# A change to a kernel

A Trainium2 kernel in Tile for eight cores. Each change is traced through the code before it is run; then its result is given, and at the end why.

## The inputs

From the reference program:

~~~python
D_MODEL = 1024
BATCH = 1
SEQ = 1024
DEPTH = 1
CHUNK = 64
EPS = 1e-6
SSD_WIDTH = D_MODEL
SSD_HEAD_DIM = 64
SSD_HEADS = SSD_WIDTH // SSD_HEAD_DIM
SSD_GROUPS = 2
SSD_STATE = 128
SSD_CONV = 4
SSD_XBC = SSD_WIDTH + 2 * SSD_GROUPS * SSD_STATE
SC_WIDTH = D_MODEL
SC_GROUPS = 16
SC_CONV = 3
MIX_WIDTH = SSD_WIDTH + SC_WIDTH
IN_SIZES = (SSD_WIDTH, SSD_XBC, SSD_HEADS, SC_WIDTH, SC_WIDTH, SC_WIDTH)
IN_COLS = SSD_WIDTH + SSD_XBC + SSD_HEADS + 3 * SC_WIDTH
FFN_HIDDEN = 2816
FFN_CONV = 3
DT_MIN = 0.001
DT_MAX = 0.1
kernel_name = "hybrid_ssd_shortconv_adaln_block"
_first_inputs = setup_float32
_narrow_inputs = setup_float32
~~~

The reference program's inputs, by name, type and shape, before any split over the cores:

~~~text
x: bfloat16 [1, 1024, 1024]
c: bfloat16 [1, 1024]
w_ada: bfloat16 [1, 1024, 6144]
b_ada: bfloat16 [1, 6144]
norm1_w: bfloat16 [1, 1024]
w_in: bfloat16 [1, 1024, 5648]
ssd_conv_w: bfloat16 [1, 4, 1536]
ssd_conv_b: bfloat16 [1, 1536]
dt_bias: bfloat16 [1, 16]
a_log: bfloat16 [1, 16]
d_skip: bfloat16 [1, 16]
ssd_norm_w: bfloat16 [1, 1024]
sc_conv_w: bfloat16 [1, 3, 1024]
sc_norm_w: bfloat16 [1, 1024]
w_out: bfloat16 [1, 2048, 1024]
norm2_w: bfloat16 [1, 1024]
w_up: bfloat16 [1, 1024, 5632]
ffn_conv_w: bfloat16 [1, 3, 5632]
ffn_conv_b: bfloat16 [1, 5632]
w_down: bfloat16 [1, 2816, 1024]
final_norm_w: bfloat16 [1024]
~~~

## The kernel

This version passes the check below. Parts that the changes do not touch are left out, as marked.

~~~python
# ... lines 1 to 3 stand in the diff
import concourse.bass as bass
from concourse import mybir
from concourse.replica_groups import get_cc_xor_peer_info
BF = mybir.dt.bfloat16
F32 = mybir.dt.float32
AF = mybir.ActivationFunctionType
ALU = mybir.AluOpType
AX = mybir.AxisListType
G8 = [list(range(8))]
# ... lines 13 to 18 stand in the diff
        "c": (None, ALL),
        "w_ada": (None, ALL, None),
        "dt_bias": (None, ALL),
        "a_log": (None, ALL),
        "d_skip": (None, ALL),
        "sc_conv_w": (None, None, ALL),
        "sc_norm_w": (None, ALL),
        "w_down": (None, "hbm", None),
    }
def _consts():
    k = np.arange(128)
    ident = np.eye(128)
# ... lines 31 to 33 left out
    ones = np.ones((128, 128))
# ... lines 35 to 38 left out
        _kernel(tc, ins, outs)
def _kernel(tc, ins, outs):
    nc = tc.nc
    V, S, G, T, SP = nc.vector, nc.scalar, nc.gpsimd, nc.tensor, nc.sync
    POOL = [mybir.EngineType.Pool]
    NL = "natural_log_exp_and_others"
    with ExitStack() as es:
        cp = es.enter_context(tc.sbuf_pool(name="const", bufs=1))
        wp = es.enter_context(tc.sbuf_pool(name="wts", bufs=1))
        md = es.enter_context(tc.sbuf_pool(name="mid", bufs=1))
        wop = es.enter_context(tc.sbuf_pool(name="wout", bufs=1))
# ... lines 50 to 63 stand in the diff
        w_ada = ins["w_ada"][0]
        wa = []
        def load_wa(q):
            t = ep.tile([128, 2048], BF, name=f"wa{q}", tag="wa", bufs=2)
            SP.dma_start(out=t[:], in_=w_ada[:, 2048 * q:2048 * (q + 1)])
            wa.append(t)
        load_wa(0)
# ... lines 71 to 77 stand in the diff
        cm = cp.tile([128, 5, 128], BF, name="cm")
        S.dma_start(out=cm[:], in_=cm_d[:, :].rearrange("p (a f) -> p a f", a=5))
        ident, tri, gt, blk, ones = (cm[:, i, :] for i in range(5))
        for i in range(4):
            load_x(i)
        vr = cp.tile([80, 128], BF, name="vr")
        G.dma_start(out=vr[32:80, :], in_=ins["b_ada"][0].rearrange("(k p) -> k p", p=128))
        for r0, nm in ((0, "norm1_w"), (8, "norm2_w"), (24, "ssd_norm_w")):
            G.dma_start(out=vr[r0:r0 + 8, :], in_=ins[nm][0].rearrange("(k p) -> k p", p=128))
        G.dma_start(out=vr[16:24, :], in_=ins["final_norm_w"][:].rearrange("(k p) -> k p", p=128))
        dtb = cp.tile([128, 2], BF, name="dtb")
        G.dma_start(out=dtb[:], in_=ins["dt_bias"][0:1, :].to_broadcast([128, 2]))
        alg = cp.tile([128, 2], BF, name="alg")
        G.dma_start(out=alg[:], in_=ins["a_log"][0:1, :].to_broadcast([128, 2]))
# ... lines 92 to 104 stand in the diff
        cr = cp.tile([9, 128], BF, name="cr")
        G.dma_start(out=cr[0:4, :], in_=ins["ssd_conv_w"][0][:, bass.ds(gid * 128, 128)])
# ... lines 107 to 117 stand in the diff
        dsk = cp.tile([128, 1], BF, name="dsk")
        for h in range(2):
            SP.dma_start(out=dsk[h * 64:(h + 1) * 64, :], in_=ins["d_skip"][0:1, h:h + 1].to_broadcast([64, 1]))
        mk_np = np.ones((8, 128), np.float32)
        mk_np[0] = 0.0
        mk_d = nc.inline_tensor(mk_np, name="halomask")
        mk = cp.tile([128, 1], F32, name="mk")
        SP.dma_start(out=mk[:], in_=mk_d[bass.ds(pid, 1), :].rearrange("a (p o) -> (a p) o", o=1))
        xo = {}
        for h in range(2):
            t = ep.tile([RH, 1024], BF, name=f"xo{h}")
            SP.dma_start(out=t[2:RH, :], in_=x[bass.ds(pid * 64 + 512 * h, 64), :])
            if h == 0:
                SP.dma_start(out=t[0:2, :], in_=x[bass.ds((pid * 64 + 1022) % 1024, 2), :])
            else:
                SP.dma_start(out=t[0:2, :], in_=x[bass.ds(pid * 64 + 510, 2), :])
# ... lines 134 to 159 stand in the diff
        S.activation(c_e[:], c_t[:], AF.Exp, scale=-1.0)
        V.tensor_scalar(c_e[:], c_e[:], 1.0, None, op0=ALU.add)
        V.reciprocal(c_e[:], c_e[:])
        c_a = cp.tile([128, 1], BF, name="c_a")
        V.tensor_tensor(c_a[:], c_t[:], c_e[:], op=ALU.mult)
        xs_raw = wk.tile([128, 3 + 1024], BF, name="xs_raw")
        bc_raw = wk.tile([64, 3 + 1024], BF, name="bc_raw")
        t_raw = wk.tile([128, 2 + 1024], BF, name="t_raw")
        G.memset(xs_raw[:, 0:3], 0.0)
        G.memset(bc_raw[:, 0:3], 0.0)
        G.memset(t_raw[:, 0:2], 0.0)
        st_f = [wk.tile([128, 128], F32, name=f"st_f{i}") for i in range(2)]
        st_b = [wk.tile([128, 128], BF, name=f"st_b{i}") for i in range(9)]
        G.memset(st_f[0][:], 0.0)
        G.memset(st_b[0][:], 0.0)
        ysx = [wk.tile([128, 8, RH], BF, name=f"ysx{h}") for h in range(2)]
        ycx = [wk.tile([128, 8, RH], BF, name=f"ycx{h}") for h in range(2)]
        G.memset(ysx[0][:, 0, 0:2], 0.0)
        G.memset(ycx[0][:, 0, 0:2], 0.0)
        yrs = [md.tile([128, 8, RH], BF, name=f"yrs{h}") for h in range(2)]
        yrc = [md.tile([128, 8, RH], BF, name=f"yrc{h}") for h in range(2)]
        vp = V.partition_id()
# ... lines 182 to 194 stand in the diff
                cc.wait_inc(cc.sems[0], 16, acquire=[ev[:]])
            every[q0] = ev
        def mod_sum(q0, nq):
            b0, nb = q0 * 16, nq * 16
            sl = mod[:, b0:b0 + nb]
# ... lines 200 to 212 stand in the diff
                for i in range(4):
                    T.transpose(tp[:, i * 128:(i + 1) * 128], xts[h * 4 + i][:, k * 128:(k + 1) * 128], ident)
                o = hT[:, k, h * 512:(h + 1) * 512]
                if k in act_ks:
                    S.activation(o, tp[:], AF.Identity, bias=sh1[:, k:k + 1], scale=a1[:, k:k + 1])
                else:
                    V.tensor_scalar(o, tp[:], a1[:, k:k + 1], sh1[:, k:k + 1], op0=ALU.mult, op1=ALU.add)
        def proj(wt, h, n=128):
            pp = mm_ps([n, 512])
            for k in range(8):
                T.matmul(pp[:], wt[:, k, :], hT[:, k, h * 512:(h + 1) * 512], start=(k == 0), stop=(k == 7))
            return pp
        def conv(raw, wv, bias, ntap, h, out):
            o = h * 512
            if bias is not None:
                V.tensor_scalar(out[:], raw[:, o + ntap - 1:o + ntap - 1 + 512], wv[:, ntap - 1:ntap], bias, op0=ALU.mult, op1=ALU.add)
# ... lines 229 to 235 stand in the diff
                cc.wait_inc(cc.sems[0], 16, acquire=[dst[:]])
        def halo(ext, h):
# ... lines 238 to 244 stand in the diff
            dps = s_ps([128, 4, 2])
            for c in range(4):
                for k in range(8):
                    T.matmul(dps[:, c, :], hT[:, k, h * 512 + c * 128:h * 512 + (c + 1) * 128], w_dt[:, k, :], start=(k == 0), stop=(k == 7))
            v = wk.tile([128, 4, 2], F32, name="v", bufs=2)
            V.tensor_tensor(v[:], dps[:], dtb[:].unsqueeze(1).to_broadcast([128, 4, 2]), op=ALU.add)
            e = wk.tile([128, 4, 2], F32, name="e", bufs=2)
            V.scalar_tensor_tensor(e[:], v[:], -1.0, v[:], op0=ALU.mult, op1=ALU.min)
            S.activation(e[:], e[:], AF.Exp)
            S.activation(e[:], e[:], AF.Ln, bias=1.0)
            D[h]["v"], D[h]["e"] = v, e
        def dt_post(h):
            v, e = D[h]["v"], D[h]["e"]
            dt = wk.tile([128, 4, 2], F32, name="dt", bufs=2)
            V.scalar_tensor_tensor(dt[:], v[:], 0.0, e[:], op0=ALU.max, op1=ALU.add)
            a = wk.tile([128, 4, 2], F32, name="a", bufs=2)
            V.tensor_tensor(a[:], dt[:], aneg[:].unsqueeze(1).to_broadcast([128, 4, 2]), op=ALU.mult)
            ab = wk.tile([128, 4, 2], BF, name="ab", bufs=2)
            V.tensor_copy(ab[:], a[:])
            abc = wk.tile([128, 8, 64], BF, name="abc", bufs=2)
            V.tensor_copy(abc[:], flat(a[:]).unsqueeze(2).to_broadcast([128, 8, 64]))
            ag = wk.tile([128, 8, 128], BF, name="ag", bufs=1)
            for j in range(8):
                V.tensor_scalar(ag[:, j, :], gt, a[:, j // 2, j % 2:j % 2 + 1], None, op0=ALU.mult)
            D[h].update(dt=dt, ab=ab, abc=abc, ag=ag)
        def seg(h):
            ab, abc, ag = D[h]["ab"], D[h]["abc"], D[h]["ag"]
# ... lines 272 to 282 left out
            for hd in range(2):
                sp_ = s_ps([128, 4, 128])
                for c in range(4):
                    T.matmul(sp_[:, c, :], ag[:, 2 * c + hd, :], tri, start=True, stop=True)
                lt = wk.tile([128, 4, 128], BF, name=f"L{hd}", bufs=2)
                S.activation(lt[:], sp_[:], AF.Exp)
                L.append(lt)
            D[h].update(dec=dec, E=E, L=L)
        def bc_proj(h):
            bcp = proj(w_bc, h, 64)
            S.activation(bc_raw[:, 3 + h * 512:3 + (h + 1) * 512], bcp[:], AF.Copy)
        def xs_proj(h):
            xsp = proj(w_xs, h)
# ... lines 296 to 302 stand in the diff
        def bc_send(h):
            bcs = wk.tile([64, 512], BF, name="bcs", bufs=2)
            S.activation(bcs[:], D[h]["bcc"][:], AF.Silu)
            rec = wk.tile([64, 8, 512], BF, name="rec")
            with tc.collective(replica_groups=G8, shared_outs=[rec[:]], sems=1) as cc:
                cc.remote_dma_broadcast_einops(rec[:], bcs[:], remote_sem=cc.sems[0], repeat="R p f -> S p R f")
                cc.wait_inc(cc.sems[0], 16, acquire=[rec[:]])
            D[h]["rec"] = rec
        def bc_select(h):
            BC = wk.tile([128, 2, 512], BF, name="BC", bufs=2)
            q = D[h]["rec"][:].rearrange("p (a b) f -> p a b f", b=4)
            g2 = (vp // 4) * 2
            V.tensor_copy(BC[0:64], q[:, :, bass.ds(g2, 1), :].rearrange("p a b f -> p (a b) f"))
            V.tensor_copy(BC[64:128], q[:, :, bass.ds(g2 + 1, 1), :].rearrange("p a b f -> p (a b) f"))
            D[h]["BC"] = BC
        def xs_silu(h):
            D[h]["xsT"] = xsT = wk.tile([128, 512], BF, name="xsT", bufs=2)
            S.activation(xsT[:], D[h]["xsc"][:], AF.Silu)
        def z_proj(h):
            zp = proj(w_z, h)
            D[h]["zs"] = zs = wk.tile([128, 512], BF, name="zs", bufs=2)
            S.activation(zs[:], zp[:], AF.Silu)
        def xs_trans(h):
            xsT, dt, dec = D[h]["xsT"], D[h]["dt"], D[h]["dec"]
            xp = tp_ps([128, 4, 128])
            for c in range(4):
                T.transpose(xp[:, c, :], xsT[:, c * 128:(c + 1) * 128], ident)
            xdt = wk.tile([128, 8, 64], BF, name="xdt", bufs=2)
            V.tensor_tensor(xdt[:], xp[:].rearrange("p c (h f) -> p (c h) f", h=2),
                            flat(dt[:]).unsqueeze(2).to_broadcast([128, 8, 64]), op=ALU.mult)
            xw = wk.tile([128, 8, 64], BF, name="xw", bufs=2)
            V.tensor_tensor(xw[:], xdt[:], dec[:, 0, :].unsqueeze(2).to_broadcast([128, 8, 64]), op=ALU.mult)
            D[h].update(xdt=xdt, xw=xw)
        def cb(h):
# ... lines 337 to 350 left out
        def ssd(h):
# ... lines 352 to 356 left out
            yd = ps.tile([128, 512], F32, name="yd", tag="yd", bufs=1)
            yo = ps.tile([128, 512], F32, name="yo", tag="yo", bufs=1)
# ... lines 359 to 362 left out
            for c in range(4):
# ... lines 364 to 366 left out
                for hd in range(2):
                    hs = slice(hd * 64, (hd + 1) * 64)
                    V.scalar_tensor_tensor(new[:, hs], old[:, hs], dec[:, 1, 2 * c + hd:2 * c + hd + 1], Sp[:, c, hs], op0=ALU.mult, op1=ALU.add)
                V.tensor_copy(st_b[gc + 1][:], new[:])
                T.matmul(yo[:, cs], st_b[gc][:], BC[:, 1, cs], start=True, stop=True)
            d.update(yd=yd, yo=yo)
        def y_out(h):
            d = D[h]
            y1 = wk.tile([128, 512], BF, name="y1")
            V.scalar_tensor_tensor(y1[:], d["xsT"][:], dskf[:], d["yd"][:], op0=ALU.mult, op1=ALU.add)
# ... lines 377 to 383 stand in the diff
            cp_ = proj(w_sc, h)
            D[h]["csb"] = csb = wk.tile([128, 512], BF, name="csb")
            S.activation(csb[:], cp_[:], AF.Copy)
        def sh_proj(h):
            hp_ = proj(w_sh, h)
            V.tensor_tensor(t_raw[:, 2 + h * 512:2 + (h + 1) * 512], D[h]["csb"][:], hp_[:], op=ALU.mult)
            D[h]["tcv"] = tcv = wk.tile([128, 512], BF, name="tcv")
            conv(t_raw, crc[:, 5:8], None, 3, h, tcv)
        def sb_proj(h):
            sb_ = proj(w_sb, h)
            D[h]["yc"] = yc = wk.tile([128, 512], BF, name="yc", bufs=2)
            V.tensor_tensor(yc[:], D[h]["tcv"][:], sb_[:], op=ALU.mult)
            D[h]["sqc"] = sq = wk.tile([128, 512], BF, name="sqc", bufs=2)
            S.activation(sq[:], yc[:], AF.Square)
# ... lines 398 to 404 stand in the diff
            V.scalar_tensor_tensor(ycx[h][:, :, 2:RH], D[h]["yc"][:].rearrange("p (s f) -> p s f", s=8), crc[:, 8:9],
                                   rb[:].rearrange("p (s f) -> p s f", s=8), op0=ALU.mult, op1=ALU.mult)
# ... lines 407 to 430 stand in the diff
        V.tensor_copy(cbc[:], cbp[:])
        crc = cp.tile([128, 9], F32, name="crc")
# ... lines 433 to 503 stand in the diff
            SP.dma_start(out=t[:], in_=ins["w_down"][0][b0 * 128:(b0 + nb) * 128, :].rearrange("(k p) f -> p k f", p=128))
            for b in range(nb):
                wd[b0 + b] = (t, b)
# ... lines 507 to 519 stand in the diff
            rl = lp.tile([128, 2, RH], F32, name="rl")
            S.activation(rl[:], stp[:], AF.Ln, bias=epst[:], scale=1.0 / 512)
            rg = lp.tile([128, 2, RH], BF, name="rg")
            S.activation(rg[:], rl[:], AF.Exp, scale=-0.5)
            for r in range(8):
                o = yrs[h][:, r, :]
# ... lines 526 to 532 stand in the diff
                    src = yrs[h][:, k, :] if k < 8 else yrc[h][:, k - 8, :]
                    T.matmul(o, wo[k // 2][:, k % 2, db * 128:(db + 1) * 128], src, start=(first and n == 0 and db % 4 == 0), stop=(last and n == len(ks) - 1 and db % 4 == 3))
        def x1_evac(h):
            for db in range(8):
                V.scalar_tensor_tensor(x1[:, db, h, :], wops[h][db // 4][:, db % 4, :], g1[:, db:db + 1], xoT[h][:, db, :], op0=ALU.mult, op1=ALU.add)
            sq2 = lp.tile([128, 8, RH], BF, name="sq2")
            S.activation(sq2[:], x1[:, :, h, :], AF.Square)
# ... lines 540 to 546 stand in the diff
            S.activation(r2[:], sp2[:], AF.Ln, bias=epst[:], scale=1.0 / 1024)
            S.activation(r2[:], r2[:], AF.Exp, scale=-0.5)
            tmp = lp.tile([128, 8, RH], BF, name="tmp2")
            V.tensor_tensor(tmp[:], x1[:, :, h, :], r2[:].unsqueeze(1).to_broadcast([128, 8, RH]), op=ALU.mult)
            for k in range(8):
                V.tensor_scalar(hs[h][:, k, :], tmp[:, k, :], a2[:, k:k + 1], sh2[:, k:k + 1], op0=ALU.mult, op1=ALU.add)
            if h == 0:
                V.tensor_scalar(hs[0][:, :, 0:2], hs[0][:, :, 0:2], mk[:], None, op0=ALU.mult)
        def pair_send(cc, sem, dst, src, acq):
            for arm in tc.SwitchCoreId(POOL, n=128):
                p = get_cc_xor_peer_info(int(arm.logical), 1)
                cc.remote_dma(dst, src, remote_sem=sem, pid=p.peer_pid, routing_id=p.peer_routing_id, dma_engine_mask=p.peer_dma_mask)
                cc.wait_inc(sem, p.peer_dma_mask.bit_count(), acquire=[acq])
        y_stat(0)
        w_out_mm(0, list(range(8, 16)) + list(range(8)), True, True)
# ... lines 562 to 662 stand in the diff
                r = lg % 8
                if r:
                    p = get_cc_xor_peer_info(lg, r)
                    cc.remote_dma(oe[po, r, :], oe[po, 0, :], remote_sem=sem, pid=p.peer_pid, routing_id=p.peer_routing_id, dma_engine_mask=p.peer_dma_mask)
                else:
# ... lines 668 to 675 stand in the diff
~~~

## The check

Each version is built for the chip and then run in the instruction-level simulator with its race detector on. The run must end, and the outputs must be finite and agree with the reference within bounds. A version can fail by a data race, a semaphore race, a deadlock, NaN or inf, wrong values, a read of memory that it has not written, or a refusal by the build. The simulator fills memory that was never written with NaN and refuses most reads of bytes that still belong to an earlier tile. Tile gives a tile its slot at its first write; tiles of one tag take their slots in the order in which the code first writes them, while other ready work may be reordered; a deadlock over slots is found when the kernel is built.

## Change 1, to the kernel above

~~~diff
--- before.py
+++ after.py
@@ -1,3 +1,4 @@
+import itertools
 from contextlib import ExitStack
 import ml_dtypes
 import numpy as np
@@ -13,6 +14,7 @@
 ALL = ("core_a", "core_b", "hbm")
 EPS = 1e-6
 NB = 11
+NWARM = 14
 RH = 66
 def input_shard_spec():
     return {
@@ -50,14 +52,21 @@
         es_early = ExitStack()
         ep = es_early.enter_context(tc.sbuf_pool(name="early", bufs=1))
         wk = es_early.enter_context(tc.sbuf_pool(name="work", bufs=1))
-        es_ps = ExitStack()
-        ps = es_ps.enter_context(tc.psum_pool(name="ps", bufs=1))
+        ps = es.enter_context(tc.psum_pool(name="ps", bufs=1))
         def mm_ps(shape, dt=F32, name="mmp"):
             return ps.tile(shape, dt, name=name, tag="mm", bufs=3)
         def s_ps(shape, dt=F32, name="sp"):
             return ps.tile(shape, dt, name=name, tag="s", bufs=2)
         def tp_ps(shape, name="tpp"):
             return ps.tile(shape, BF, name=name, tag="tp", bufs=1)
+        gates = {}
+        def gated(key, ins_):
+            gates.setdefault(key, []).append(ins_)
+            return ins_
+        def open_gate(key, ins_):
+            for d in gates.pop(key, []):
+                tc.add_manual_dep(d.ins, ins_.ins.name,
+                                  mybir.DependencyInfo(mybir.DependencyClass.Sync, mybir.DependencyReason.DATA), reason="pace loads")
         S.preload_act_table_set(NL)
         c_t = cp.tile([128, 1], BF, name="c_t")
         SP.dma_start(out=c_t[:], in_=ins["c"][0].rearrange("(p o) -> p o", o=1))
@@ -71,7 +80,7 @@
         x = ins["x"][0]
         xts = {}
         def load_x(i):
-            t = ep.tile([128, 1024], BF, name="xt", tag="xt", bufs=4)
+            t = ep.tile([128, 1024], BF, name=f"xt{i}")
             SP.dma_start(out=t[:], in_=x[i * 128:(i + 1) * 128, :])
             xts[i] = t
         cm_d = nc.inline_tensor(_consts(), name="cmat")
@@ -92,13 +101,12 @@
         pid = SP.partition_id()
         gid = G.partition_id()
         win = ins["w_in"][0]
-        def load_win(col, n, name):
+        def load_win(col, n, name, gate=None):
             t = ep.tile([128, 8, n], BF, name=name)
-            SP.dma_start(out=t[:], in_=win[:, bass.ds(pid * n + col, n)].rearrange("(k p) f -> p k f", p=128))
+            d = SP.dma_start(out=t[:], in_=win[:, bass.ds(pid * n + col, n)].rearrange("(k p) f -> p k f", p=128))
+            if gate:
+                gated(gate, d)
             return t
-        w_dt = load_win(2560, 2, "w_dt")
-        w_bc = load_win(2048, 64, "w_bc")
-        w_xs = load_win(1024, 128, "w_xs")
         cb5 = cp.tile([5, 64], BF, name="cb5")
         G.dma_start(out=cb5[0:4, :], in_=ins["ssd_conv_w"][0][:, bass.ds(gid * 64 + 1024, 64)])
         G.dma_start(out=cb5[4:5, :], in_=ins["ssd_conv_b"][0:1, bass.ds(gid * 64 + 1024, 64)])
@@ -107,11 +115,14 @@
         G.dma_start(out=cr[4:5, :], in_=ins["ssd_conv_b"][0:1, bass.ds(gid * 128, 128)])
         G.dma_start(out=cr[5:8, :], in_=ins["sc_conv_w"][0])
         G.dma_start(out=cr[8:9, :], in_=ins["sc_norm_w"][:, :])
+        w_bc = load_win(2048, 64, "w_bc", "mod")
+        w_dt = load_win(2560, 2, "w_dt")
         for i in range(4, 8):
             load_x(i)
+        w_xs = load_win(1024, 128, "w_xs")
         w_z = load_win(0, 128, "w_z")
         w_sc = load_win(3600, 128, "w_sc")
-        w_sh = load_win(4624, 128, "w_sh")
+        w_sh = load_win(4624, 128, "w_sh", "bc0")
         w_sb = load_win(2576, 128, "w_sb")
         load_wa(1)
         load_wa(2)
@@ -134,26 +145,38 @@
             xo[h] = t
         fr = cp.tile([88, 128], BF, name="fr")
         par = pid % 2
+        wo = {}
+        def load_wo(j, gate=None):
+            t = wop.tile([128, 2, 1024], BF, name=f"wo{j}")
+            d = SP.dma_start(out=t[:], in_=ins["w_out"][0][j * 256:(j + 1) * 256, :].rearrange("(k p) f -> p k f", p=128))
+            if gate:
+                gated(gate, d)
+            wo[j] = t
+        load_wo(4)
+        load_wo(5)
+        load_wo(6, "bc1")
+        load_wo(7)
+        load_wo(0)
+        load_wo(1)
         for t in range(4):
             src = ins["ffn_conv_w"][0][t:t + 1, :] if t < 3 else ins["ffn_conv_b"][0:1, :]
             for gv in range(2):
                 SP.dma_start(out=fr[t * 22 + gv * 11:t * 22 + gv * 11 + 11, :],
                              in_=src[:, bass.ds(par * 1408 + gv * 2816, 1408)].rearrange("t (k p) -> (t k) p", p=128))
-        wo = []
-        for j in range(8):
-            t = wop.tile([128, 2, 1024], BF, name=f"wo{j}")
-            jj = (j + 4) % 8
-            SP.dma_start(out=t[:], in_=ins["w_out"][0][jj * 256:(jj + 1) * 256, :].rearrange("(k p) f -> p k f", p=128))
-            wo.append(t)
-        wo = wo[4:] + wo[:4]
+        load_wo(2, "y0")
+        load_wo(3)
         wug, wuv = {}, {}
         wup = ins["w_up"][0]
-        for b0, nb in ((0, 2), (2, 3), (5, 3), (8, 3)):
+        def load_wu(pool, b0, nb, gate=None):
             for dct, off in ((wug, 0), (wuv, 2816)):
-                t = wp.tile([128, 8, nb * 128], BF, name=f"wu{off}_{b0}")
-                SP.dma_start(out=t[:], in_=wup[:, bass.ds(par * 1408 + off + b0 * 128, nb * 128)].rearrange("(k p) f -> p k f", p=128))
+                t = pool.tile([128, 8, nb * 128], BF, name=f"wu{off}_{b0}")
+                d = SP.dma_start(out=t[:], in_=wup[:, bass.ds(par * 1408 + off + b0 * 128, nb * 128)].rearrange("(k p) f -> p k f", p=128))
+                if gate:
+                    gated(gate, d)
                 for b in range(nb):
                     dct[b0 + b] = (t, b)
+        load_wu(wp, 0, 2)
+        load_wu(wp, 2, 3, "y1")
         epst = cp.tile([128, 1], F32, name="epst")
         V.memset(epst[:], EPS)
         c_e = cp.tile([128, 1], F32, name="c_e")
@@ -182,13 +205,17 @@
         mod = cp.tile([128, 48], F32, name="mod")
         mine = {}
         every = {}
+        D = [{}, {}]
+        oe = md.tile([128, 8, 1024], BF, name="oe")
         def mod_mm(q0, nq):
             nb = nq * 16
             pp = s_ps([128, nb])
             for j in range(nb):
                 T.matmul(pp[:, j:j + 1], wa[q0 + j // 16][:, (j % 16) * 128:(j % 16 + 1) * 128], c_a[:], start=True, stop=True)
             m = cp.tile([128, nb], F32, name=f"mine{q0}")
-            V.tensor_copy(m[:], pp[:])
+            d = V.tensor_copy(m[:], pp[:])
+            if q0 == 0:
+                open_gate("mod", d)
             ev = cp.tile([128, 8, nb], F32, name=f"every{q0}")
             with tc.collective(replica_groups=G8, shared_outs=[ev[:]], sems=1) as cc:
                 cc.remote_dma_broadcast_einops(ev[:], m[:], remote_sem=cc.sems[0], repeat="R p f -> S p R f")
@@ -200,13 +227,21 @@
             V.tensor_reduce(sl, every[q0][:].rearrange("p r f -> p f r"), axis=AX.X, op=ALU.add)
             V.tensor_tensor(sl, sl, bada[:, b0:b0 + nb], op=ALU.add)
         hT = ep.tile([128, 8, 1024], BF, name="hT")
-        def x_norm(i):
-            j = wk.tile([128, 1024], BF, name="junk")
-            r = wk.tile([128, 1], F32, name="rsx", bufs=8)
-            S.activation(j[:], xts[i][:], AF.Square, accum_out=r[:])
+        def x_norm(h, dve):
+            r = wk.tile([128, 4], F32, name="rsx", bufs=2)
+            for i in range(4):
+                if i in dve:
+                    j = wk.tile([128, 1024], BF, name="junkv")
+                    V.scalar_tensor_tensor(j[:], xts[h * 4 + i][:], 1.0, xts[h * 4 + i][:], op0=ALU.mult, op1=ALU.mult, accum_out=r[:, i:i + 1])
+                else:
+                    j = wk.tile([128, 1024], BF, name="junk")
+                    S.activation(j[:], xts[h * 4 + i][:], AF.Square, accum_out=r[:, i:i + 1])
             S.activation(r[:], r[:], AF.Ln, bias=epst[:], scale=1.0 / 1024)
             S.activation(r[:], r[:], AF.Exp, scale=-0.5)
-            V.tensor_scalar(xts[i][:], xts[i][:], r[:], None, op0=ALU.mult)
+            D[h]["rsx"] = r
+        def x_scale(h):
+            for i in range(4):
+                V.tensor_scalar(xts[h * 4 + i][:], xts[h * 4 + i][:], D[h]["rsx"][:, i:i + 1], None, op0=ALU.mult)
         def x_trans(h, act_ks):
             for k in range(8):
                 tp = mm_ps([128, 512], BF, name="tpx")
@@ -229,7 +264,8 @@
             else:
                 V.tensor_scalar(out[:], raw[:, o + ntap - 1:o + ntap - 1 + 512], wv[:, ntap - 1:ntap], None, op0=ALU.mult)
             for j in range(ntap - 1):
-                V.scalar_tensor_tensor(out[:], raw[:, o + j:o + j + 512], wv[:, j:j + 1], out[:], op0=ALU.mult, op1=ALU.add)
+                d = V.scalar_tensor_tensor(out[:], raw[:, o + j:o + j + 512], wv[:, j:j + 1], out[:], op0=ALU.mult, op1=ALU.add)
+            return d
         def a2a(src, dst):
             with tc.collective(replica_groups=G8, shared_outs=[dst[:]], sems=1) as cc:
                 cc.remote_dma_broadcast_einops(dst[:], src[:], remote_sem=cc.sems[0], rearrange="R p S f -> S p R f")
@@ -238,7 +274,6 @@
             G.tensor_copy(ext[h][:, 1:8, 0:2], ext[h][:, 0:7, 64:66])
             if h == 1:
                 G.tensor_copy(ext[1][:, 0, 0:2], ext[0][:, 7, 64:66])
-        D = [{}, {}]
         def flat(t):
             return t.rearrange("p c h -> p (c h)")
         def dt_mm(h):
@@ -296,7 +331,7 @@
             S.activation(xs_raw[:, 3 + h * 512:3 + (h + 1) * 512], xsp[:], AF.Copy)
         def bc_conv(h):
             D[h]["bcc"] = bcc = wk.tile([64, 512], BF, name="bcc", bufs=2)
-            conv(bc_raw, cbc, cbc[:, 4:5], 4, h, bcc)
+            open_gate(f"bc{h}", conv(bc_raw, cbc, cbc[:, 4:5], 4, h, bcc))
         def xs_conv(h):
             D[h]["xsc"] = xsc = wk.tile([128, 512], BF, name="xsc", bufs=2)
             conv(xs_raw, crc, crc[:, 4:5], 4, h, xsc)
@@ -377,7 +412,8 @@
             y2 = wk.tile([128, 512], BF, name="y2")
             V.tensor_tensor(y2[:], d["yo"][:], d["E"][:], op=ALU.mult)
             V.tensor_tensor(y1[:], y1[:], y2[:], op=ALU.add)
-            V.tensor_tensor(ysx[h][:, :, 2:RH], y1[:].rearrange("p (s f) -> p s f", s=8), d["zs"][:].rearrange("p (s f) -> p s f", s=8), op=ALU.mult)
+            d_ = V.tensor_tensor(ysx[h][:, :, 2:RH], y1[:].rearrange("p (s f) -> p s f", s=8), d["zs"][:].rearrange("p (s f) -> p s f", s=8), op=ALU.mult)
+            open_gate(f"y{h}", d_)
             halo(ysx, h)
             a2a(ysx[h], yrs[h])
         def sc_proj(h):
@@ -398,7 +434,7 @@
         def sc_norm(h):
             ssp = s_ps([128, 512])
             T.matmul(ssp[:], blk, D[h]["sqc"][:], start=True, stop=True)
-            rr = wk.tile([128, 512], F32, name="rr")
+            rr = wk.tile([128, 512], F32, name="rr", tag="ag")
             S.activation(rr[:], ssp[:], AF.Ln, bias=epst[:], scale=1.0 / 64)
             rb = wk.tile([128, 512], BF, name="rb")
             S.activation(rb[:], rr[:], AF.Exp, scale=-0.5)
@@ -407,24 +443,14 @@
             halo(ycx, h)
             a2a(ycx[h], yrc[h])
         mod_mm(0, 1)
+        wps = mm_ps([128, 512])
+        for _ in range(NWARM):
+            T.matmul(wps[:], ident, cm[:, 0:4, :], start=True, stop=True)
         vec = cp.tile([128, 80], F32, name="vec")
         vps = tp_ps([128, 80])
         T.transpose(vps[:], vr[:], ident[0:80, 0:80])
         V.tensor_copy(vec[:], vps[:])
         n1, n2, fn, sn, bada = vec[:, 0:8], vec[:, 8:16], vec[:, 16:24], vec[:, 24:32], vec[:, 32:80]
-        for i in range(4):
-            x_norm(i)
-        mod_sum(0, 1)
-        a1 = cp.tile([128, 8], F32, name="a1")
-        V.scalar_tensor_tensor(a1[:], mod[:, 8:16], 1.0, n1, op0=ALU.add, op1=ALU.mult)
-        sh1 = mod[:, 0:8]
-        x_trans(0, (1, 3, 5))
-        aneg = cp.tile([128, 2], F32, name="aneg")
-        S.activation(aneg[:], alg[:], AF.Exp)
-        V.tensor_scalar(aneg[:], aneg[:], -1.0, None, op0=ALU.mult)
-        dt_mm(0)
-        bc_proj(0)
-        dt_post(0)
         cbc = cp.tile([64, 5], F32, name="cbc")
         cbp = tp_ps([64, 5])
         T.transpose(cbp[:], cb5[:], ident[0:5, 0:5])
@@ -433,71 +459,86 @@
         crp = tp_ps([128, 9])
         T.transpose(crp[:], cr[:], ident[0:9, 0:9])
         V.tensor_copy(crc[:], crp[:])
+        aneg = cp.tile([128, 2], F32, name="aneg")
+        S.activation(aneg[:], alg[:], AF.Exp)
+        V.tensor_scalar(aneg[:], aneg[:], -1.0, None, op0=ALU.mult)
+        x_norm(0, (1, 3))
+        x_scale(0)
+        mod_sum(0, 1)
+        G.memset(oe[:], 0.0)
+        a1 = cp.tile([128, 8], F32, name="a1")
+        V.scalar_tensor_tensor(a1[:], mod[:, 8:16], 1.0, n1, op0=ALU.add, op1=ALU.mult)
+        sh1 = mod[:, 0:8]
+        x_trans(0, (1, 3, 5))
+        bc_proj(0)
+        dt_mm(0)
         bc_conv(0)
+        x_norm(1, ())
+        S.preload_act_table_set("silu_and_others")
+        bc_send(0)
         xs_proj(0)
+        z_proj(0)
+        dt_post(0)
+        x_scale(1)
+        xs_conv(0)
+        xs_silu(0)
+        x_trans(1, (1, 3, 5, 7))
+        S.preload_act_table_set(NL)
+        sc_proj(0)
+        bc_proj(1)
         seg(0)
-        for i in range(4, 8):
-            x_norm(i)
-        x_trans(1, (1, 3, 5, 7))
         dt_mm(1)
-        bc_proj(1)
+        bc_conv(1)
+        xs_trans(0)
+        sh_proj(0)
+        bc_select(0)
+        cb(0)
+        sb_proj(0)
+        ssd(0)
+        sc_norm(0)
         dt_post(1)
-        xs_conv(0)
-        bc_conv(1)
+        seg(1)
+        S.preload_act_table_set("silu_and_others")
+        bc_send(1)
         xs_proj(1)
-        seg(1)
-        bc_send(0)
-        xs_silu(0)
-        z_proj(0)
-        bc_send(1)
+        z_proj(1)
+        dskf = cp.tile([128, 1], F32, name="dskf")
+        V.tensor_copy(dskf[:], dsk[:])
+        y_out(0)
         xs_conv(1)
         xs_silu(1)
-        z_proj(1)
+        mod_mm(1, 2)
+        sc_proj(1)
         S.preload_act_table_set(NL)
-        mod_mm(1, 2)
-        dskf = cp.tile([128, 1], F32, name="dskf")
-        V.tensor_copy(dskf[:], dsk[:])
-        xs_trans(0)
-        sc_proj(0)
-        bc_select(0)
-        cb(0)
-        sh_proj(0)
-        ssd(0)
-        sb_proj(0)
-        y_out(0)
         xs_trans(1)
-        sc_norm(0)
-        sc_proj(1)
+        sh_proj(1)
+        sb_proj(1)
+        sc_norm(1)
         bc_select(1)
         cb(1)
-        sh_proj(1)
         ssd(1)
+        xoT = []
+        for h in range(2):
+            xop = mm_ps([128, 8, RH], BF, name="xop")
+            for k in range(8):
+                T.transpose(xop[:, k, :], xo[h][:, k * 128:(k + 1) * 128], ident[0:RH, 0:RH])
+            t = md.tile([128, 8, RH], BF, name=f"xoT{h}")
+            S.activation(t[:], xop[:], AF.Copy)
+            xoT.append(t)
+        y_out(1)
         mod_sum(1, 2)
         g1, sh2, g2v = mod[:, 16:24], mod[:, 24:32], mod[:, 40:48]
         a2 = cp.tile([128, 8], F32, name="a2")
         V.scalar_tensor_tensor(a2[:], mod[:, 32:40], 1.0, n2, op0=ALU.add, op1=ALU.mult)
-        y_out(1)
-        sb_proj(1)
-        xoT = []
-        for h in range(2):
-            xop = tp_ps([128, 8, RH])
-            for k in range(8):
-                T.transpose(xop[:, k, :], xo[h][:, k * 128:(k + 1) * 128], ident[0:RH, 0:RH])
-            t = md.tile([128, 8, RH], BF, name=f"xoT{h}")
-            V.tensor_copy(t[:], xop[:])
-            xoT.append(t)
         fcv = cp.tile([128, 4, 22], F32, name="fcv")
-        fp = tp_ps([128, 88])
+        fp = mm_ps([128, 88], BF, name="fp")
         T.transpose(fp[:], fr[:], ident[0:88, 0:88])
-        V.tensor_copy(fcv[:].rearrange("p a f -> p (a f)"), fp[:])
-        sc_norm(1)
-        es_ps.close()
-        ps2 = es.enter_context(tc.psum_pool(name="ps2", bufs=1, reuse_waits="tile"))
-        def u_ps(shape, dt=F32, name="up"):
-            return ps2.tile(shape, dt, name=name, tag="u", bufs=5)
+        S.activation(fcv[:].rearrange("p a f -> p (a f)"), fp[:], AF.Copy)
         es_early.close()
         wdp = es.enter_context(tc.sbuf_pool(name="wdn", bufs=1, reuse_waits="tile"))
         lp = es.enter_context(tc.sbuf_pool(name="late", bufs=1, reuse_waits="tile"))
+        load_wu(wdp, 5, 3)
+        load_wu(wdp, 8, 3)
         wd = {}
         for b0, nb in ((0, 4), (4, 4), (8, 3)):
             t = wdp.tile([128, nb, 1024], BF, name=f"wd{b0}")
@@ -507,13 +548,13 @@
         x1 = lp.tile([128, 8, 2, RH], F32, name="x1")
         hs = [lp.tile([128, 8, RH], BF, name=f"hs{h}") for h in range(2)]
         hp = [lp.tile([128, 8, RH], BF, name=f"hp{h}") for h in range(2)]
-        pt = lp.tile([128, 8, 128], BF, name="pt")
-        pr = lp.tile([128, 8, 128], BF, name="pr")
+        pt = [lp.tile([128, 8, 64], BF, name=f"pt{h}") for h in range(2)]
+        pr = [lp.tile([128, 8, 64], BF, name=f"pr{h}") for h in range(2)]
         wops = [None, None]
         def y_stat(h):
             sq = lp.tile([128, 8, RH], BF, name="sqy")
             V.tensor_tensor(sq[:], yrs[h][:], yrs[h][:], op=ALU.mult)
-            stp = ps2.tile([128, 2, RH], F32, name="stp", tag="st", bufs=1)
+            stp = ps.tile([128, 2, RH], F32, name="stp", tag="tp", bufs=1)
             for g in range(2):
                 for r in range(4):
                     T.matmul(stp[:, g, :], ones, sq[:, g * 4 + r, :], start=(r == 0), stop=(r == 3))
@@ -526,7 +567,7 @@
                 V.scalar_tensor_tensor(o, o, sn[:, r:r + 1], rg[:, r // 4, :], op0=ALU.mult, op1=ALU.mult)
         def w_out_mm(h, ks, first, last):
             if first:
-                wops[h] = [u_ps([128, 4, RH], name="op") for _ in range(2)]
+                wops[h] = [(mm_ps, s_ps)[h]([128, 4, RH], name="op") for _ in range(2)]
             for db in range(8):
                 o = wops[h][db // 4][:, db % 4, :]
                 for n, k in enumerate(ks):
@@ -540,7 +581,7 @@
             D[h]["sq2"] = sq2
         def norm2(h):
             sq2 = D[h]["sq2"]
-            sp2 = ps2.tile([128, RH], F32, name="sp2", tag="st", bufs=1)
+            sp2 = ps.tile([128, RH], F32, name="sp2", tag="tp", bufs=1)
             for k in range(8):
                 T.matmul(sp2[:], ones, sq2[:, k, :], start=(k == 0), stop=(k == 7))
             r2 = lp.tile([128, RH], F32, name="r2")
@@ -562,101 +603,85 @@
         x1_evac(0)
         y_stat(1)
         norm2(0)
-        oe = lp.tile([128, 8, 1024], BF, name="oe")
-        G.memset(oe[:], 0.0)
-        cc = es.enter_context(tc.collective(replica_groups=G8, shared_outs=[hp[0][:], hp[1][:], pr[:], oe[:]], sems=6, alternate_barrier_sems=True))
+        cc = es.enter_context(tc.collective(replica_groups=G8, shared_outs=[hp[0][:], hp[1][:], pr[0][:], pr[1][:], oe[:]], sems=6, alternate_barrier_sems=True))
         pair_send(cc, cc.sems[0], hp[0][:], hs[0][:], hp[0][:])
-        w_out_mm(1, list(range(8)), True, False)
-        w_out_mm(1, list(range(8, 16)), False, True)
+        w_out_mm(1, list(range(8, 16)) + list(range(8)), True, True)
         x1_evac(1)
-        act = lp.tile([128, NB, 4, 64], BF, name="act")
+        act = [lp.tile([128, NB, 2, 64], BF, name=f"act{h}") for h in range(2)]
         ups = {}
-        segs = (hs[0], hp[0], hs[1], hp[1])
-        def up_mm(i, ss):
+        cyc = itertools.cycle(("mm", "yd", "mm", "yo", "mm"))
+        def u_ps(shape, name):
+            tag = next(cyc)
+            return ps.tile(shape, F32, name=name, tag=tag, bufs=3 if tag == "mm" else 1)
+        def up_mm(h, i, ss):
             if 0 in ss:
-                ups[i] = [u_ps([128, 4, RH], name="u") for _ in range(2)]
-            for gv, dct in ((0, wug), (1, wuv)):
-                t, b = dct[i]
-                for s_ in ss:
+                ups[i] = u_ps([128, 2, 2, RH], "u")
+            for s_ in ss:
+                for gv, dct in ((0, wug), (1, wuv)):
+                    t, b = dct[i]
                     for k in range(8):
-                        T.matmul(ups[i][gv][:, s_, :], t[:, k, b * 128:(b + 1) * 128], segs[s_][:, k, :], start=(k == 0), stop=(k == 7))
-        def up_post(i):
+                        T.matmul(ups[i][:, gv, s_, :], t[:, k, b * 128:(b + 1) * 128], (hs, hp)[s_][h][:, k, :], start=(k == 0), stop=(k == 7))
+        def up_post(h, i):
             gvt = []
             for gv in range(2):
                 col = gv * 11 + i
-                u = ups[i][gv]
-                t = lp.tile([128, 4, 64], BF, name=f"cv{gv}", bufs=3)
+                u = ups[i][:, gv]
+                t = lp.tile([128, 2, 64], BF, name=f"cv{gv}", bufs=4)
                 S.activation(t[:], u[:, :, 2:66], AF.Identity, bias=fcv[:, 3, col:col + 1], scale=fcv[:, 2, col:col + 1])
                 V.scalar_tensor_tensor(t[:], u[:, :, 1:65], fcv[:, 1, col:col + 1], t[:], op0=ALU.mult, op1=ALU.add)
                 V.scalar_tensor_tensor(t[:], u[:, :, 0:64], fcv[:, 0, col:col + 1], t[:], op0=ALU.mult, op1=ALU.add)
                 gvt.append(t)
-            D[0][f"gv{i}"] = gvt
-        def up_gate(i):
-            gvt = D[0].pop(f"gv{i}")
+            D[h][f"gv{i}"] = gvt
+        def up_gate(h, i):
+            gvt = D[h].pop(f"gv{i}")
             S.activation(gvt[0][:], gvt[0][:], AF.Silu)
-            V.tensor_tensor(act[:, i, :, :], gvt[0][:], gvt[1][:], op=ALU.mult)
-        up_mm(0, (0, 1))
-        up_mm(1, (0, 1))
-        norm2(1)
-        pair_send(cc, cc.sems[1], hp[1][:], hs[1][:], hp[1][:])
-        up_mm(0, (2,))
-        up_mm(1, (2,))
-        up_mm(0, (3,))
-        up_post(0)
-        up_mm(1, (3,))
-        up_post(1)
-        up_gate(0)
-        for i in range(2, NB):
-            up_mm(i, (0, 1, 2, 3))
-            up_post(i)
-            up_gate(i - 1)
-        up_gate(NB - 1)
-        S.preload_act_table_set(NL)
-        def down_mm(o, db, ss):
+            V.tensor_tensor(act[h][:, i, :, :], gvt[0][:], gvt[1][:], op=ALU.mult)
+        def down_mm(o, db, h, s_):
             for k in range(NB):
                 t, b = wd[k]
-                T.matmul(o, t[:, b, db * 128:(db + 1) * 128], act[:, k, ss, :], start=(k == 0), stop=(k == NB - 1))
-        for q in range(4):
-            dp = u_ps([128, 2, 2, 64], name="dp")
-            for d2 in range(2):
-                down_mm(dp[:, d2], 2 * q + d2, slice(1, 4, 2))
-            S.activation(pt[:, 2 * q:2 * q + 2, :], dp[:].rearrange("p a b f -> p a (b f)"), AF.Copy)
-            if q % 2:
-                pair_send(cc, cc.sems[2 + q // 2], pr[:, 2 * q - 2:2 * q + 2, :], pt[:, 2 * q - 2:2 * q + 2, :], pr[:, 2 * q - 2:2 * q + 2, :])
-        xr = x1
-        prv = pr[:].rearrange("p k (a f) -> p k a f", a=2)
+                T.matmul(o, t[:, b, db * 128:(db + 1) * 128], act[h][:, k, s_, :], start=(k == 0), stop=(k == NB - 1))
+        def down_peer(h):
+            for q in range(2):
+                dp = u_ps([128, 4, 64], "dp")
+                for d4 in range(4):
+                    down_mm(dp[:, d4, :], 4 * q + d4, h, 1)
+                S.activation(pt[h][:, 4 * q:4 * q + 4, :], dp[:], AF.Copy)
+            pair_send(cc, cc.sems[2 + h], pr[h][:], pt[h][:], pr[h][:])
+        down = {}
         out_d = outs[0][0]
-        down = {}
         def fin_mm(h):
-            down[h] = [u_ps([128, 4, 64], name="dn") for _ in range(2)]
+            down[h] = [u_ps([128, 4, 64], "dn") for _ in range(2)]
             for db in range(8):
-                down_mm(down[h][db // 4][:, db % 4, :], db, 2 * h)
-        def fin_xr():
+                down_mm(down[h][db // 4][:, db % 4, :], db, h, 0)
+        def fin_x2(h):
+            x2 = lp.tile([128, 8, 64], F32, name="x2", bufs=2)
+            sq3 = lp.tile([128, 8, 64], BF, name="sq3", bufs=2)
+            xw_ = lp.tile([128, 8, 64], BF, name="xw_", bufs=2)
             for db in range(8):
-                V.scalar_tensor_tensor(xr[:, db, :, 2:RH], prv[:, db, :, :], g2v[:, db:db + 1], x1[:, db, :, 2:RH], op0=ALU.mult, op1=ALU.add)
+                V.scalar_tensor_tensor(x1[:, db, h, 2:RH], pr[h][:, db, :], g2v[:, db:db + 1], x1[:, db, h, 2:RH], op0=ALU.mult, op1=ALU.add)
+            for q in range(2):
+                qs = slice(4 * q, 4 * q + 4)
+                for d4 in range(4):
+                    db = q * 4 + d4
+                    V.scalar_tensor_tensor(x2[:, db, :], down[h][q][:, d4, :], g2v[:, db:db + 1], x1[:, db, h, 2:RH], op0=ALU.mult, op1=ALU.add)
+                S.activation(sq3[:, qs, :], x2[:, qs, :], AF.Square)
+                V.tensor_tensor(xw_[:, qs, :], x2[:, qs, :], fn[:, qs].unsqueeze(2).to_broadcast([128, 4, 64]), op=ALU.mult)
+            D[h].update(sq3=sq3, xw_=xw_)
         def fin_post(h):
             po = slice(64 * h, 64 * h + 64)
-            fps = ps2.tile([128, 1], F32, name="fps", tag="fp", bufs=1)
-            otp = ps2.tile([128, 8, 128], BF, name="otp", tag="ot", bufs=1)
-            for hf in range(2):
-                x2 = lp.tile([128, 4, 64], F32, name="x2", bufs=2)
-                for d4 in range(4):
-                    db = hf * 4 + d4
-                    V.scalar_tensor_tensor(x2[:, d4, :], down[h][hf][:, d4, :], g2v[:, db:db + 1], xr[:, db, h, 2:RH], op0=ALU.mult, op1=ALU.add)
-                sq3 = lp.tile([128, 4, 64], BF, name="sq3", bufs=2)
-                S.activation(sq3[:], x2[:], AF.Square)
-                xw_ = lp.tile([128, 4, 64], BF, name="xw_", bufs=2)
-                V.tensor_tensor(xw_[:], x2[:], fn[:, hf * 4:hf * 4 + 4].unsqueeze(2).to_broadcast([128, 4, 64]), op=ALU.mult)
-                for d4 in range(4):
-                    db = hf * 4 + d4
-                    T.matmul(fps[po, :], sq3[:, d4, :], ones[:, 0:1], start=(db == 0), stop=(db == 7))
-                for d4 in range(4):
-                    db = hf * 4 + d4
-                    T.transpose(otp[po, db, :], xw_[:, d4, :], ident)
+            fps = ps.tile([128, 1], F32, name="fps", tag="s", bufs=2)
+            otp = ps.tile([128, 8, 128], BF, name="otp", tag="tp", bufs=1)
+            sq3, xw_ = D[h]["sq3"], D[h]["xw_"]
+            for db in range(8):
+                T.matmul(fps[po, :], sq3[:, db, :], ones[:, 0:1], start=(db == 0), stop=(db == 7))
+            for db in range(8):
+                T.transpose(otp[po, db, :], xw_[:, db, :], ident)
             rf = lp.tile([128, 1], F32, name="rf", bufs=2)
             S.activation(rf[po, :], fps[po, :], AF.Ln, bias=epst[po, :], scale=1.0 / 1024)
             S.activation(rf[po, :], rf[po, :], AF.Exp, scale=-0.5)
             V.tensor_scalar(oe[po, 0, :], otp[po].rearrange("p a f -> p (a f)"), rf[po, :], None, op0=ALU.mult)
+        def fin_out(h):
+            po = slice(64 * h, 64 * h + 64)
             sem = cc.sems[4 + h]
             for arm in tc.SwitchCoreId(POOL, n=128):
                 lg = int(arm.logical)
@@ -668,8 +693,40 @@
                     n = sum(get_cc_xor_peer_info(lg + q, q).peer_dma_mask.bit_count() for q in range(1, 8))
                     cc.wait_inc(sem, n, acquire=[oe[po, 1:8, :]])
             SP.dma_start(out=out_d[512 * h:512 * (h + 1), :].rearrange("(r i) d -> i r d", r=8), in_=oe[po, :, :])
+        S.preload_act_table_set(NL)
+        NPRE = 3
+        for i in range(NPRE):
+            up_mm(0, i, (0,))
+        norm2(1)
+        pair_send(cc, cc.sems[1], hp[1][:], hs[1][:], hp[1][:])
+        S.preload_act_table_set("silu_and_others")
+        for i in range(NB):
+            up_mm(0, i, (1,) if i < NPRE else (0, 1))
+            up_post(0, i)
+            if i:
+                up_gate(0, i - 1)
+        up_mm(1, 0, (0,))
+        up_gate(0, NB - 1)
+        up_mm(1, 0, (1,))
+        down_peer(0)
+        up_post(1, 0)
         fin_mm(0)
-        fin_xr()
+        up_mm(1, 1, (0, 1))
+        up_post(1, 1)
+        S.preload_act_table_set(NL)
+        fin_x2(0)
+        fin_post(0)
+        fin_out(0)
+        S.preload_act_table_set("silu_and_others")
+        up_gate(1, 0)
+        for i in range(2, NB):
+            up_mm(1, i, (0, 1))
+            up_post(1, i)
+            up_gate(1, i - 1)
+        up_gate(1, NB - 1)
+        S.preload_act_table_set(NL)
+        down_peer(1)
         fin_mm(1)
-        fin_post(0)
+        fin_x2(1)
         fin_post(1)
+        fin_out(1)
~~~

### Trace

1. The hunks in order.
 - Import of `itertools`; constant `NWARM = 14`.
 - `ps` moves to `es`; helpers `gated` and `open_gate`.
 - `xt` becomes eight tiles.
 - `load_win` takes gates; the weight loads are reordered.
 - `load_wo` and `load_wu` with gates; `wu` blocks 5 and 8 go to `wdp`.
 - `D` and `oe` move up, `oe` into `md`; a gate opens in `mod_mm`.
 - `x_norm` works per half with some DVE sums; `x_scale` is new.
 - `conv` returns its last instruction; `bc_conv` and `y_out` open gates.
 - `rr` takes tag "ag"; 14 warm matmuls write `wps`.
 - The front-end calls are reordered; `xop` and `fp` use tag "mm".
 - `stp`, `sp2`, `otp` use "tp"; `fps` uses "s"; `wops` uses "mm"/"s".
 - `pt`, `pr`, `act` are split per half; `u_ps` cycles over tags.
 - The tail is reordered half by half.

2. PSUM space. "mm" 3, "s" 2, "tp" 1, "yd" 1, "yo" 1: eight banks, the 8 × 2 KiB per partition that the Trainium skill's PSUM page gives. Largest new tiles: `otp` 8·128·2 = 2048 B, `ups` 2·2·66·4 = 1056 B, `wops` 4·66·4 = 1056 B, `xop` 8·66·2 = 1056 B. Each fits one bank.

3. SBUF space, early phase, as a difference from the version that fits. `xt`: 4 × 2048 to 8 × 2048, +8192. `wp` loses blocks 5 and 8: four tiles of 8·384·2 = 6144, −24576. `oe` in `md`: 8·1024·2, +16384. `junkv` +2048, `rr` −2048 since `ag` is 8·128·2 = 2048 and `rr` is 512·4 = 2048. `rsx` goes from 8 small slots to 2. The net is zero or a little below, so it fits. Late: `wdp` holds 22528 + 24576 = 47104 B, `lp` loses `oe`; together they lie well below the freed `ep` (about 55 KiB) and `wk` (above 60 KiB).

4. Gates: can one close a cycle? `d = V.tensor_copy(m[:], pp[:])` opens "mod" for `w_bc`; that copy needs `wa0` and `c_a`, not `w_bc`. "bc0" holds `w_sh`; `bc_conv(0)` needs `w_bc`, `hT`, `cbc`. "bc1" holds `wo6`, "y0" `wo2`, "y1" the two `wu` tiles of block 2; no `y_out` reads `wo` or `wu`. The SP queue could close a cycle behind a held DMA only if something feeding the gate were queued after it. Read in the opposite direction, the edge would make the compute wait for a load that itself waits for nothing later: no cycle either. Every `gated` call precedes its `open_gate`, and all five keys are opened.

5. `rr` under tag "ag", one slot. First writes in code order: `ag` in `dt_post(0)`, `rr` in `sc_norm(0)`, `ag` in `dt_post(1)`, `rr` in `sc_norm(1)`. Does `sc_norm(0)` need anything after `dt_post(1)`? It needs `sqc` from `sb_proj(0)`, which needs `sh_proj(0)` and `sc_proj(0)`, all earlier. `ag`'s readers in `seg(0)` and `seg(1)` stand before the following `rr`. The chain runs forward.

6. `x_norm`. Tiles 1 and 3 of half 0 go through `V.scalar_tensor_tensor(... accum_out=r[:, i:i + 1])` with an fp32 accumulator; 1.0·x·x summed along the free dimension is the wanted square sum. All four columns of `r` are written, two by DVE and two by ACT, before `Ln` reads `r[:]`. `x_scale(h)` precedes `x_trans(h)` for both halves. Whether this operation accepts an accumulator output the Trainium skill does not say by name; it does describe operations that also write out an accumulator. A residual doubt remains there.

7. Warm matmuls: `wps[:]` is [128, 512], the moving operand `cm[:, 0:4, :]` is [128, 4, 128], both 512 columns of the bf16 constants. The result is never read; the slot is released after PE's last write. The different ranks are a small doubt over a builder check only.

8. Front-end order. `D` exists before `x_norm`; `cbc` and `crc` before `bc_conv(0)`; `aneg` before `dt_post(0)`; `dskf` before `y_out(0)`; `seg(0)` before `xs_trans(0)`, which reads `dec`. `rec` has one slot: `bc_send(0)`, `bc_select(0)`, `bc_send(1)`, `bc_select(1)` alternate. `csb` and `tcv` alternate too. `yd`/`yo`: `ssd(0)`, `y_out(0)`, `ssd(1)`, `y_out(1)`. `seg(1)` still comes before `y_out(0)`, as it did before, so the hidden buffer count of `E` meets no new demand. `halo` for half 1 still follows half 0. `bc_conv(0)` reads `bc_raw` columns 0 to 514 while `bc_proj(1)` writes from 515.

9. `wo` indices: the old list, rotated, gave `wo[0]` rows 0 to 255; the dictionary does the same, and keys 4, 5, 6, 7, 0, 1, 2, 3 are all loaded. `wu` blocks 2+3+3+3 = 11 = `NB`. No `ep` or `wk` tile is named after `es_early.close()`; `xoT` and `oe` lie in `md`.

10. `u_ps` by hand. Half 0: i=0 mm, 1 yd, 2 mm, 3 yo, 4 mm, 5 mm, 6 yd, 7 mm, 8 yo, 9 mm, 10 mm. Then `up_mm(1, 0)` yd, `dp` mm and yo, `down[0]` mm and mm, `up_mm(1, 1)` yd. Is the yd of (1, 0) free by then? `up_post(1, 0)` stands before it. The loop i=2..10 takes mm, yo, mm, mm, yd, mm, yo, mm, mm; the last four are yd, mm, yo, mm. `down[0]` holds two mm slots until `fin_x2(0)`, before the loop. The three early tiles hold mm, yd, mm while `hp[0]` arrives; that send needs no PSUM. No slot cycle.

11. Accumulation flags. In `up_mm` each (`s_`, `gv`) group of eight matmuls finishes before the next start in its bank. The PSUM page says a first matmul clears bits and not data, so finished groups survive, also when segment 1 follows much later. In `w_out_mm(1, ...)` start is set only at `db % 4 == 0`, n = 0; the other three regions find clear bits and overwrite.

12. Half split. `gvt` is [128, 2, 64] and `act[h][:, i, :, :]` the same; `s_` 0 is own, 1 is the pair's. `down_peer` uses 1 and `fin_mm` 0, matching the old slots. `cv` tiles: at most three outstanding against four. Every `gv{i}` is popped once: half 0 by the loop plus `NB - 1`, half 1 by `up_gate(1, 0)`, the loop from 1, and `NB - 1`. `ups[0]` is overwritten for half 1 after `up_post(0, 0)`.

13. Semaphores. 0 and 1 serve `hp`, `2 + h` serves `pr[h]`, `4 + h` the output: six, each used for one exchange. On Pool all cores run pair 0, pair 1, peer 0, out 0, peer 1, out 1; `fin_out(0)` on core 0 waits only for sends that precede any later exchange. No circular wait.

14. `oe`: `G.memset(oe[:], 0.0)` fills all rows long before the collective that lists `oe` opens, so remote rows cannot land ahead of it. The SP store of half 0 reads partitions 0 to 63 while `fin_post(1)` writes 64 to 127. `fin_x2` updates `x1` of half h in place after `norm2(h)` has read it, and `pr[h]` was acquired in `pair_send`.

15. Table sets. The build places a load wherever one is needed, by the ScalarE page, so a `preload_act_table_set` in an unlucky place costs time, not values.

16. Forecast: a pass. The riskiest new access is the reuse of `yd`, `yo` and "mm" banks in the tail, closed by each tile's last reader (such as `up_post`, the Copy in `down_peer` and `fin_x2`) standing before the reuse. The remaining doubts are builder refusals: the accumulator output in step 6 and the ranks in step 7.

Verdict before the run: it passes the check (chance of passing: 82 in 100).

### Result

The version passed the check.

## Why change 1 passed

A near version deadlocked:

~~~text
concourse.bass_interp.DeadlockException: Deadlock detected!
Tile rr_756 (needed by I-757, InstActivation from kernel.py::438) is waiting for a slot of tag 'ag' of pool 'work' (bufs=1); all of that tag's slots are held by ag_745.
Tile sp_771 (needed by I-772, InstMatmult from kernel.py::314) is waiting for a slot of tag 's' of pool 'ps' (bufs=2); all of that tag's slots are held by sp_754, sp_766.
If the tiles on a line above must be live at the same time, raise bufs= for their tag or give some of them another tag.
Core 0, ins I-213, InstDMACopy from kernel.py::151 deadlocked waiting for instruction I-828, InstTensorTensor from kernel.py::415 to complete in instruction I-213
[cut]
~~~

From that version to this one:

~~~diff
--- before.py
+++ after.py
@@ -496,6 +496,6 @@
         sb_proj(0)
         ssd(0)
+        sc_norm(0)
         dt_post(1)
-        sc_norm(0)
         seg(1)
         S.preload_act_table_set("silu_and_others")
~~~

The tightest place is `rr = wk.tile([128, 512], F32, name="rr", tag="ag")`. It now shares one slot with `ag`, since `ag` has `bufs=1`. Tile fills a tag in the order of first writes, so each `ag` must have its last read in `seg` before the next `rr` is written.

The call order gives this: `seg(0)`, `sc_norm(0)`, `dt_post(1)`, `seg(1)`, `sc_norm(1)`. The line that keeps it right is `sc_norm(0)` standing before `dt_post(1)`.

The near version put `dt_post(1)` first, so the second `ag` took the slot. Its message then says `rr_756` waits for `ag_745`. That `ag` is freed only after the matmuls of `seg(1)` on `ag[:, 2 * c + hd, :]`. `seg(1)` in turn waits for a slot of tag 's', held by `sp_754` and `sp_766`. `sp_754` is likely `ssp` of `sc_norm(0)`, which the `Ln` activation cannot read out until `rr` has its slot. That closes the cycle. What holds `sp_766` is likely in the left-out lines of `seg`.

I-213, likely `load_wo(2, "y0")`, waiting for I-828 in `y_out(0)`, is likely a consequence.

The rule, one slot filled in code order, comes from the statement of the check, and the message shows it.

On a chip. No chip run of this version is shown, and a pass in the simulator leaves that open.

The trace in hindsight. The forecast was right. Step 5 decided it, with the `rr`/`ag` order and the readers in `seg`.

Step 2: "Largest new tiles" lists 1056 B tiles but omits `wps`, 512·4 = 2048 B, which still fits one bank.

Step 12: "at most three outstanding against four" holds but is loose. `up_gate(1, 0)` runs before `up_post(1, 2)`, so at most two are outstanding per name.

Step 13: "`fin_out(0)` on core 0 waits" is loose: `cc.wait_inc` itself holds no engine here, and later accesses of the acquired rows wait.

Step 4 left the gate's direction open. The near message shows the load waiting for the compute. The pass settles the accumulator output of step 6 and the ranks of step 7 for this build. Step 3's `wk` size rests partly on left-out lines.

To carry over. When a tile is moved onto another tile's single-slot tag and calls are reordered, list the first writes of that tag in code order and check that each tile's last reader can finish before the next first write, including the PSUM slots that reader needs.
